# Deeper software-pipeline leads for the score and scan stages of the attention phase

A Trainium2 kernel in raw Bass, reviewed for correctness before it was run.

## The reference

~~~python
import math
import jax, jax.numpy as jnp
from jax import lax
import numpy as np
D_MODEL = 1024
BATCH = 1
SEQ = 2048
DEPTH = 1
N_MIXERS = 4
BLOCK = 128
EPS = 1e-6
SB_HEADS = 16
SB_HEAD_DIM = D_MODEL // SB_HEADS
SB_WIDTH = SB_HEADS * SB_HEAD_DIM
GM_WIDTH = 2 * D_MODEL
GM_CHUNK = 128
GM_GROUPS = 16
CV_WIDTH = 2 * D_MODEL
CV_KERNEL = 31
FX_HEADS = 16
FX_HEAD_DIM = D_MODEL // FX_HEADS
FX_WIDTH = FX_HEADS * FX_HEAD_DIM
kernel_name = "hybrid_sb_gmlp_conv_fox_trunk"
def _layer_counts():
    return [len(range(kind, DEPTH, N_MIXERS)) for kind in range(N_MIXERS)]
def rmsnorm(x, g):
    xf = x.astype(jnp.float32)
    y = xf * lax.rsqrt(jnp.mean(xf * xf, axis=-1, keepdims=True) + EPS)
    return (y * g.astype(jnp.float32)).astype(x.dtype)
def layernorm(x, g, b):
    xf = x.astype(jnp.float32)
    mu = jnp.mean(xf, axis=-1, keepdims=True)
    xc = xf - mu
    var = jnp.mean(xc * xc, axis=-1, keepdims=True)
    y = xc * lax.rsqrt(var + EPS) * g.astype(jnp.float32) + b.astype(jnp.float32)
    return y.astype(x.dtype)
def stick_breaking_attention(q, k, v):
    B, S, H, Dh = q.shape
    scale = 1.0 / math.sqrt(Dh)
    outs = []
    for t0 in range(0, S, BLOCK):
        kend = t0 + BLOCK
        z = jnp.einsum('bthd,bshd->bhts', q[:, t0:kend], k[:, :kend]).astype(jnp.float32) * scale
        t_idx = t0 + jnp.arange(BLOCK)[:, None]
        s_idx = jnp.arange(kend)[None, :]
        mask = s_idx < t_idx
        log_beta = jax.nn.log_sigmoid(z)
        log_rem = jnp.where(mask, jax.nn.log_sigmoid(-z), 0.0)
        after = lax.cumsum(log_rem, axis=3, reverse=True) - log_rem
        w = jnp.where(mask, jnp.exp(log_beta + after), 0.0)
        outs.append(jnp.einsum('bhts,bshd->bthd', w.astype(v.dtype), v[:, :kend]))
    return jnp.concatenate(outs, axis=1)
def forgetting_attention(q, k, v, log_f):
    B, S, H, Dh = q.shape
    scale = 1.0 / math.sqrt(Dh)
    cum = jnp.cumsum(log_f, axis=1).transpose(0, 2, 1)
    outs = []
    for t0 in range(0, S, BLOCK):
        kend = t0 + BLOCK
        logits = jnp.einsum('bthd,bshd->bhts', q[:, t0:kend], k[:, :kend]).astype(jnp.float32) * scale
        logits = logits + cum[:, :, t0:kend, None] - cum[:, :, None, :kend]
        t_idx = t0 + jnp.arange(BLOCK)[:, None]
        s_idx = jnp.arange(kend)[None, :]
        p = jax.nn.softmax(jnp.where(s_idx <= t_idx, logits, -jnp.inf), axis=-1)
        outs.append(jnp.einsum('bhts,bshd->bthd', p.astype(v.dtype), v[:, :kend]))
    return jnp.concatenate(outs, axis=1)
def mixer_stick_breaking(h, w_in, w_out):
    B, S, _ = h.shape
    proj = jnp.einsum('bsd,de->bse', h, w_in)
    q, k, v, g = jnp.split(proj, 4, axis=-1)
    hs = (B, S, SB_HEADS, SB_HEAD_DIM)
    o = stick_breaking_attention(q.reshape(hs), k.reshape(hs), v.reshape(hs)).reshape(B, S, SB_WIDTH)
    return jnp.einsum('bse,ed->bsd', o * jax.nn.silu(g), w_out)
def mixer_chunked_gmlp(h, w_in, v_ln_g, v_ln_b, w_s, b_s, w_out):
    B, S, _ = h.shape
    proj = jnp.einsum('bsd,de->bse', h, w_in)
    uv, g = proj[..., :2 * GM_WIDTH], proj[..., 2 * GM_WIDTH:]
    uv = jax.nn.gelu(uv)
    u, v = jnp.split(uv, 2, axis=-1)
    v = layernorm(v, v_ln_g, v_ln_b)
    tril = jnp.tril(jnp.ones((GM_CHUNK, GM_CHUNK), w_s.dtype))
    vc = v.reshape(B, S // GM_CHUNK, GM_CHUNK, GM_GROUPS, GM_WIDTH // GM_GROUPS)
    s = jnp.einsum('gts,bnsgc->bntgc', w_s * tril, vc) + b_s.T[None, None, :, :, None]
    o = u * s.reshape(B, S, GM_WIDTH)
    return jnp.einsum('bse,ed->bsd', o * jax.nn.silu(g), w_out)
def mixer_conformer_conv(h, w_in, conv_w, conv_b, ln_g, ln_b, w_out):
    proj = jnp.einsum('bsd,de->bse', h, w_in)
    a, b, g = jnp.split(proj, 3, axis=-1)
    y = a * jax.nn.sigmoid(b)
    y = lax.conv_general_dilated(
        y, conv_w[:, None, :], window_strides=(1,), padding=[(CV_KERNEL - 1, 0)],
        dimension_numbers=('NWC', 'WIO', 'NWC'), feature_group_count=CV_WIDTH) + conv_b
    y = jax.nn.silu(layernorm(y, ln_g, ln_b))
    return jnp.einsum('bse,ed->bsd', y * jax.nn.silu(g), w_out)
def mixer_forgetting(h, w_in, b_f, w_out):
    B, S, _ = h.shape
    proj = jnp.einsum('bsd,de->bse', h, w_in)
    q = proj[..., :FX_WIDTH]
    k = proj[..., FX_WIDTH:2 * FX_WIDTH]
    v = proj[..., 2 * FX_WIDTH:3 * FX_WIDTH]
    g = proj[..., 3 * FX_WIDTH:4 * FX_WIDTH]
    f_logit = proj[..., 4 * FX_WIDTH:].astype(jnp.float32) + b_f.astype(jnp.float32)
    log_f = jax.nn.log_sigmoid(f_logit)
    hs = (B, S, FX_HEADS, FX_HEAD_DIM)
    o = forgetting_attention(q.reshape(hs), k.reshape(hs), v.reshape(hs), log_f).reshape(B, S, FX_WIDTH)
    return jnp.einsum('bse,ed->bsd', o * jax.nn.silu(g), w_out)
def setup_inputs(seed: int = 0) -> dict:
    key = jax.random.key(seed)
    ks = iter(jax.random.split(key, 32))
    nA, nB, nC, nD = _layer_counts()
    f32 = jnp.float32
    def nrm(shape, scale):
        return jax.random.normal(next(ks), shape, f32) * scale
    def gain(n, width):
        return 1.0 + nrm((n, width), 0.02)
    d_in = D_MODEL ** -0.5
    return {
        "x": nrm((BATCH, SEQ, D_MODEL), 1.0),
        "a_norm": gain(nA, D_MODEL),
        "a_w_in": nrm((nA, D_MODEL, 4 * SB_WIDTH), d_in),
        "a_w_out": nrm((nA, SB_WIDTH, D_MODEL), SB_WIDTH ** -0.5),
        "b_norm": gain(nB, D_MODEL),
        "b_w_in": nrm((nB, D_MODEL, 3 * GM_WIDTH), d_in),
        "b_v_ln_g": gain(nB, GM_WIDTH),
        "b_v_ln_b": nrm((nB, GM_WIDTH), 0.02),
        "b_w_s": nrm((nB, GM_GROUPS, GM_CHUNK, GM_CHUNK), GM_CHUNK ** -0.5),
        "b_b_s": 1.0 + nrm((nB, GM_GROUPS, GM_CHUNK), 0.1),
        "b_w_out": nrm((nB, GM_WIDTH, D_MODEL), GM_WIDTH ** -0.5),
        "c_norm": gain(nC, D_MODEL),
        "c_w_in": nrm((nC, D_MODEL, 3 * CV_WIDTH), d_in),
        "c_conv_w": nrm((nC, CV_KERNEL, CV_WIDTH), CV_KERNEL ** -0.5),
        "c_conv_b": nrm((nC, CV_WIDTH), 0.02),
        "c_ln_g": gain(nC, CV_WIDTH),
        "c_ln_b": nrm((nC, CV_WIDTH), 0.02),
        "c_w_out": nrm((nC, CV_WIDTH, D_MODEL), CV_WIDTH ** -0.5),
        "d_norm": gain(nD, D_MODEL),
        "d_w_in": nrm((nD, D_MODEL, 4 * FX_WIDTH + FX_HEADS), d_in),
        "d_b_f": 3.0 + nrm((nD, FX_HEADS), 0.5),
        "d_w_out": nrm((nD, FX_WIDTH, D_MODEL), FX_WIDTH ** -0.5),
        "final_norm": 1.0 + nrm((D_MODEL,), 0.02),
    }
def reference(x, a_norm, a_w_in, a_w_out, b_norm, b_w_in, b_v_ln_g, b_v_ln_b, b_w_s, b_b_s, b_w_out,
              c_norm, c_w_in, c_conv_w, c_conv_b, c_ln_g, c_ln_b, c_w_out,
              d_norm, d_w_in, d_b_f, d_w_out, final_norm):
    for i in range(DEPTH):
        kind, j = i % N_MIXERS, i // N_MIXERS
        if kind == 0:
            x = x + mixer_stick_breaking(rmsnorm(x, a_norm[j]), a_w_in[j], a_w_out[j])
        elif kind == 1:
            x = x + mixer_chunked_gmlp(rmsnorm(x, b_norm[j]), b_w_in[j], b_v_ln_g[j], b_v_ln_b[j],
                                       b_w_s[j], b_b_s[j], b_w_out[j])
        elif kind == 2:
            x = x + mixer_conformer_conv(rmsnorm(x, c_norm[j]), c_w_in[j], c_conv_w[j], c_conv_b[j],
                                         c_ln_g[j], c_ln_b[j], c_w_out[j])
        else:
            x = x + mixer_forgetting(rmsnorm(x, d_norm[j]), d_w_in[j], d_b_f[j], d_w_out[j])
    return rmsnorm(x, final_norm)
_drawn_inputs = setup_inputs
def setup_inputs(seed=0):
    import zlib
    import numpy as np
    out = dict(_drawn_inputs(seed))
    spreads = {}
    factors = {'a_norm': 4.658, 'final_norm': 2.825}
    for name, (base, spread) in spreads.items():
        noise = np.random.default_rng([zlib.crc32(name.encode()), seed]).standard_normal(out[name].shape)
        drawn = base * np.exp(spread * noise) if base else spread * noise
        out[name] = __import__('jax').numpy.asarray(drawn.astype(out[name].dtype))
    for name, factor in factors.items():
        out[name] = (out[name] * factor).astype(out[name].dtype)
    return out
~~~

## The kernel before

This version passed the check below.

Parts that the change does not touch are left out, as marked.

~~~python
import concourse.bass as bass
from concourse import mybir
from contextlib import ExitStack
F32 = mybir.dt.float32
F32R = mybir.dt.float32r
BF16 = mybir.dt.bfloat16
ALU = mybir.AluOpType
ACT = mybir.ActivationFunctionType
P = 128
S = 2048
D = 1024
H = 16
DH = D // H
KT = D // P
NB = S // P
CH = 512
NC = S // CH
CB = CH // P
EPS = 1e-6
Z_SCALE = DH ** -0.5
F32_BYTES = 4
TILE = KT * P * F32_BYTES
HEAD = S * F32_BYTES
TOP = 229344
AT_W_HI = TOP - TILE
AT_W_LO = TOP - 2 * TILE
AT_KL = AT_W_LO - 3 * HEAD // NC
AT_KH = AT_KL - HEAD
AT_Q = AT_KH - HEAD
AT_DV = AT_Q - HEAD
AT_SPARE = AT_DV - HEAD
# ... lines 32 to 50 left out
CHAIN = 5
def phase_norm_and_v(nc, x, xT, a_norm, w_v, w_qkg, v_dram, hT_hi, hT_lo, ident, raw, xT_row, s_tile, s_vout, s_zout,
                     tile0_hi, tile0_lo):
    with ExitStack() as ctx:
        def sb(name, shape, dt):
            return ctx.enter_context(nc.sbuf_tensor(name, shape, dt))
        def pb(name):
            return ctx.enter_context(nc.psum_tensor(name, [P, CH], F32))
        def sem(name):
            return ctx.enter_context(nc.semaphore(name))
# ... lines 61 to 97 left out
        QW = KT // 2
# ... lines 99 to 342 left out
def phase_qkg(nc, w_qkg, v_dram, qk_hi, qk_lo, g_dram, dv_dram, hT_hi, hT_lo, raw, scale_row, s_wraw, s_vout,
              s_zout, tile0_hi, tile0_lo, head0, s_chunk, dv_head0, s_dv0, s_out):
    with ExitStack() as ctx:
        def sb(name, shape, dt):
            return ctx.enter_context(nc.sbuf_tensor(name, shape, dt))
        def sem(name):
            return ctx.enter_context(nc.semaphore(name))
# ... lines 350 to 356 left out
        dv = place(nc, "dv_parts", [P, H, 2, DH], F32R, AT_KH)
        pp = [[ctx.enter_context(nc.psum_tensor(f"proj_ps{p}{c}", [P, CH], F32)) for c in range(NC)] for p in range(2)]
        s_whi1 = sem("tile1_hi_ready")
        s_wlo1 = sem("tile1_lo_ready")
        s_whi = sem("w_hi_ready")
        s_wlo = sem("w_lo_ready")
        s_pp = sem("projection_ready")
        s_scaled = sem("projection_scaled")
        s_ohi = sem("out_hi_ready")
        s_olo = sem("out_lo_ready")
        s_passed = sem("waits_passed_qkg")
        s_va = sem("v_loaded")
        s_dif = sem("dv_ready")
        s_dhi = sem("dv_hi_ready")
        s_dlo = sem("dv_lo_ready")
        s_dout = sem("dv_stored")
        NT = 3 * KT
        NQK = 2 * KT
        with nc.Block() as block:
            @block.sync
            def _(sp):
                sp.dma_start(w_raw[:, 0, :, :], w_qkg[2]).then_inc(s_wraw[0], 16)
                sp.wait_ge(s_zout, 16)
                for p in range(2):
                    sp.wait_ge(s_vout[p], 16 * NB)
                sp.dma_start(va[:], v_dram[0:P, :]).then_inc(s_va, 16)
                sp.dma_start(vb[:], v_dram[1:P + 1, :]).then_inc(s_va, 16)
                def load_dv(t):
                    sp.dma_start(va[:], v_dram[bass.ds(t * P, P), :]).then_inc(s_va, 16)
                    sp.dma_start(vb[:], v_dram[bass.ds(t * P + 1, P), :]).then_inc(s_va, 16)
                def store_dv(t):
                    sp.wait_ge(s_dlo, t + 1)
                    pass_waits(sp, s_passed)
                    sp.dma_start(dv_dram[:, :, t, :].rearrange("h p n -> p h n"),
                                 as_f32(dv[:]).rearrange("p h a n -> p h (a n)")).then_inc(s_dout, 16)
                def load(t, p, first=False):
                    if first:
                        sp.wait_ge(s_wlo1, 1)
                    else:
                        sp.wait_ge(s_wlo, t - 1)
                    sp.dma_start(w_raw[:, p, :, :], w_qkg[t + 2]).then_inc(s_wraw[p], 16)
                def half_ready(t, h):
                    sp.wait_ge(s_olo, NC * t + NC // 2 * (h + 1))
                    return slice(h * S // 2, (h + 1) * S // 2)
                def store(t):
                    rows = bass.ds(t * P, P)
                    for h in range(2):
                        cols = half_ready(t, h)
                        sp.dma_start(qk_hi[rows, cols], out_hi[h][:].rearrange("p c n -> p (c n)")).then_inc(s_out[h], 16)
                        sp.dma_start(qk_lo[rows, cols], out_lo[h][:].rearrange("p c n -> p (c n)")).then_inc(s_out[h], 16)
                def store_gate(t):
                    for h in range(2):
                        cols = half_ready(t, h)
                        sp.dma_start(g_dram[bass.ds((t - NQK) * P, P), cols],
                                     out_lo[h][:].rearrange("p c n -> p (c n)")).then_inc(s_out[h], 16)
                for p in range(2):
                    if p == 1:
                        load(p, p, True)
                    store_dv(p)
                    load_dv(p + 1)
                    store(p)
                with sp.Fori(1, NQK // 2 - 1) as i:
                    for p in range(2):
                        load(2 * i + p, p)
                        store_dv(2 * i + p)
                        load_dv(2 * i + p + 1)
                        store(2 * i + p)
                for p in range(2):
                    load(NQK - 2 + p, p)
                    store_dv(NQK - 2 + p)
                    if p == 0:
                        load_dv(NQK - 1)
                    store(NQK - 2 + p)
                for p in range(2):
                    load(NQK + p, p)
                for h in range(2):
                    sp.wait_ge(s_out[h], 32 * NQK)
                sp.wait_ge(s_dout, 16 * NB)
                for j in range(NC):
                    load_chunk(sp, head0, qk_hi, qk_lo, j, s_chunk[j], with_lo=j < NC - 1)
                sp.dma_start(as_f32(dv_head0[:]), dv_dram[0]).then_inc(s_dv0, 16)
                for p in range(2):
                    store_gate(NQK + p)
                with sp.Fori(NQK // 2 + 1, NT // 2 - 1) as i:
                    for p in range(2):
                        load(2 * i + p, p)
                        store_gate(2 * i + p)
                for p in range(2):
                    store_gate(NT - 2 + p)
            @block.gpsimd
            def _(pool):
                def split(t, p):
                    pool.wait_ge(s_wraw[p], 8 * (t - p) + 16)
                    pool.wait_ge(s_pp, NC * (t - 1))
                    pass_waits(pool, s_passed)
                    nc.gpsimd.tensor_copy(w_hi[p][:], w_raw[:, p, :, :]).then_inc(s_whi, 1)
                    pool.wait_ge(s_whi, t - 1)
                    nc.gpsimd.tensor_tensor(w_lo[p][:], w_raw[:, p, :, :], as_f32(w_hi[p][:]), ALU.subtract).then_inc(s_wlo, 1)
                with pool.Fori(1, NT // 2) as i:
                    for p in range(2):
                        split(2 * i + p, p)
            @block.tensor
            def _(pe):
                def tile(t, p, first):
                    if not first:
                        pe.wait_ge(s_wlo, t - 1)
                    elif p == 1:
                        pe.wait_ge(s_wlo1, 1)
                    for c in range(NC):
                        if not first:
                            pe.wait_ge(s_scaled, NC * (t - 2) + c + 1)
                        cols = slice(c * CH, (c + 1) * CH)
                        for k in range(KT):
                            for n, (a, b) in enumerate(((w_hi, hT_hi), (w_hi, hT_lo), (w_lo, hT_hi))):
                                last = nc.tensor.matmul(pp[p][c][:], a[p][:, k, :], b[:, k, cols],
                                                        start=(k == 0 and n == 0), stop=(k == KT - 1 and n == 2))
                        last.then_inc(s_pp, 1)
                for p in range(2):
                    tile(p, p, True)
                with pe.Fori(1, NT // 2) as i:
                    for p in range(2):
                        tile(2 * i + p, p, False)
            @block.scalar
            def _(act):
                def tile_hi(t, func):
                    for c in range(NC):
                        h, n = c // (NC // 2), c % (NC // 2)
                        act.wait_ge(s_scaled, NC * t + c + 1)
                        out = out_hi[h][:, n, :]
                        nc.scalar.activation(out.bitcast(F32R) if func == ACT.Copy else out, out_lo[h][:, n, :],
                                             func).then_inc(s_ohi, 1)
                def dv_hi_of(t, first=False):
                    act.wait_ge(s_dif, t + 1)
                    if not first:
                        act.wait_ge(s_dout, 16 * t)
                    nc.scalar.activation(dv[:, :, 0, :], va[:].rearrange("p (h n) -> p h n", h=H),
                                         ACT.Copy).then_inc(s_dhi, 1)
                act.wait_ge(s_wraw[1], 16)
                nc.scalar.activation(w_hi[1][:], w_raw[:, 1, :, :], ACT.Copy).then_inc(s_whi1, 1)
                for p in range(2):
                    dv_hi_of(p, first=(p == 0))
                    tile_hi(p, ACT.Copy)
                with act.Fori(1, NQK // 2) as i:
                    for p in range(2):
                        dv_hi_of(2 * i + p)
                        tile_hi(2 * i + p, ACT.Copy)
                with act.Fori(NQK // 2, NT // 2) as i:
                    for p in range(2):
                        tile_hi(2 * i + p, ACT.Sigmoid)
            @block.vector
            def _(dve):
                def dv_lo(t):
                    dve.wait_ge(s_dhi, t + 1)
                    nc.vector.tensor_tensor(dv[:, :, 1, :], va[:].rearrange("p (h n) -> p h n", h=H),
                                            as_f32(dv[:, :, 0, :]), ALU.subtract).then_inc(s_dlo, 1)
                def dif(t):
                    dve.wait_ge(s_va, 32 * (t + 1))
                    nc.vector.tensor_tensor(va[:], vb[:], va[:], ALU.subtract).then_inc(s_dif, 1)
                def tile_lo(t, p, op, stores):
                    def second(c):
                        h, n = c // (NC // 2), c % (NC // 2)
                        dve.wait_ge(s_ohi, NC * t + c + 1)
                        nc.vector.tensor_tensor(out_lo[h][:, n, :], out_lo[h][:, n, :], out_hi[h][:, n, :], op).then_inc(s_olo, 1)
                    for c in range(NC):
                        h, n = c // (NC // 2), c % (NC // 2)
                        if stores is not None and n == 0:
                            dve.wait_ge(s_out[h], stores)
                        dve.wait_ge(s_pp, NC * t + c + 1)
                        nc.vector.tensor_tensor(out_lo[h][:, n, :], pp[p][c][:], scale_row[:, c * CH:(c + 1) * CH],
                                                ALU.mult).then_inc(s_scaled, 1)
                        second(c)
                dve.wait_ge(s_whi1, 1)
                nc.vector.tensor_tensor(w_lo[1][:], w_raw[:, 1, :, :], as_f32(w_hi[1][:]), ALU.subtract).then_inc(s_wlo1, 1)
                for p in range(2):
                    dif(p)
                    dv_lo(p)
                    tile_lo(p, p, ALU.subtract, 32 * p if p else None)
                with dve.Fori(1, NQK // 2) as i:
                    for p in range(2):
                        dif(2 * i + p)
                        dv_lo(2 * i + p)
                        tile_lo(2 * i + p, p, ALU.subtract, 64 * i + 32 * p)
                with dve.Fori(NQK // 2, NT // 2) as i:
                    for p in range(2):
                        tile_lo(2 * i + p, p, ALU.mult, 16 * (2 * i + p) + 16 * NQK)
def load_chunk(sp, head, qk_hi, qk_lo, j, loaded, with_hi=True, with_lo=True):
    q_t, kh_t, kl_t = head
    cols = slice(j * CH, (j + 1) * CH)
    for half in range(2):
        rows = slice(half * DH, (half + 1) * DH)
        if with_hi:
            sp.dma_start(as_f32(q_t[rows, cols]), (qk_hi, qk_lo)[half][0:DH, cols]).then_inc(loaded, 16)
            sp.dma_start(as_f32(kh_t[rows, cols]), qk_hi[D:D + DH, cols]).then_inc(loaded, 16)
        if with_lo:
            sp.dma_start(as_f32(kl_t[rows, cols]), qk_lo[D:D + DH, cols]).then_inc(loaded, 16)
def head_steps():
    return [(c, j, r) for c in range(NC) for j in range(c, NC) for r in range(CB)]
STEPS = head_steps()
HS = len(STEPS)
PAIR = 2 * HS
LEAD_SCORES = 9
LEAD_SCAN = 6
LEAD_TURN = 3
RU, RZ, RT, RO = 4, 2, 4, 2
def phase_attention(nc, qk_hi, qk_lo, v_dram, dv_dram, g_dram, w_out, o_hi, o_lo, wo_hi, wo_lo, ident, vT, head0,
                    s_chunk, dv_head0, s_dv, s_gout, s_oout, first_hi, first_lo, gate1, s_gate1):
    with ExitStack() as ctx:
        def sb(name, shape, dt):
            return ctx.enter_context(nc.sbuf_tensor(name, shape, dt))
        def pb(name):
            return ctx.enter_context(nc.psum_tensor(name, [P, CH], F32))
        def sem(name):
            return ctx.enter_context(nc.semaphore(name))
        q_t = [head0[0], sb("q_parts1", [P, S], F32R)]
        kh_t = [head0[1], sb("k_hi_twice1", [P, S], F32R)]
        kl_t = [head0[2], sb("k_lo_twice1", [P, S], F32R)]
        dv_t = [dv_head0, sb("dv_head1", [P, NB, P], F32R)]
        v_first = place(nc, "v_first_rows", [NB, D], F32, AT_SPARE)
        og_hi = place(nc, "first_o_hi", [P, KT, GT], F32, AT_KL)
        og_lo = place(nc, "first_o_lo", [P, KT, GT], F32, AT_DV)
        gate = place(nc, "first_gate", [P, KT, GT], F32, AT_SPARE)
        u_t = [[sb(f"u{n}_{r}", [P, CH], F32) for r in range(CB)] for n in range(RU)]
        rt_hi = [sb(f"r_turned_hi{n}", [P, CH], F32R) for n in range(RT)]
        rt_lo = [sb(f"r_turned_lo{n}", [P, CH], F32R) for n in range(RT)]
        o_st = [sb(f"o_stage{n}", [P, CH], F32) for n in range(RO)]
        wo_raw = place(nc, "w_out_raw", [P, D], F32, TOP - TILE)
        unbroken = sb("unbroken", [P, CH], F32)
        z_ps = [pb(f"z_ps{n}") for n in range(RZ)]
        t_ps = [pb(f"turn_ps{n}") for n in range(RT)]
        o_ps = [pb(f"o_ps{n}") for n in range(RO)]
        s_qk = [sem(f"qk_loaded{p}") for p in range(2)]
        s_const = sem("constants_ready")
        s_z = sem("scores_ready")
        s_u = sem("u_ready")
        s_r = sem("scan_ready")
        s_t = sem("turned")
        s_hi = sem("r_hi_ready")
        s_lo = sem("r_lo_ready")
        s_o = sem("o_ready")
        s_ost = sem("o_evacuated")
        s_vfirst = sem("v_first_loaded")
        s_vturned = sem("v_first_turned")
        s_vT = sem("v_first_ready")
        s_group = [sem(f"first_group_part_loaded{n}") for n in range(2)]
        s_gated = sem("first_group_steps")
        s_passed = sem("waits_passed_attention")
        s_woraw = sem("w_out_raw_loaded")
        s_wohi = sem("w_out_hi_ready")
        s_wolo = sem("w_out_lo_ready")
        NLOAD = 6 * 16
        def score_cols(m):
            c, j, r = STEPS[m % HS]
            return r * P if j == c else 0
        def sigma_block(m):
            c, j, r = STEPS[m % HS]
            return CB - 1 - r if j == c else r
        def turn_width(m):
            c, j, r = STEPS[m % HS]
            return (sigma_block(m) + 1) * P if j == c else CH
        with nc.Block() as block:
            @block.sync
            def _(sp):
                def load(h, p):
                    rows = bass.ds(h * DH, DH)
                    krows = bass.ds(h * DH + D, DH)
                    for half in range(2):
                        part = slice(half * DH, (half + 1) * DH)
                        sp.dma_start(as_f32(q_t[p][part, :]), (qk_hi, qk_lo)[half][rows, :]).then_inc(s_qk[p], 16)
                        sp.dma_start(as_f32(kh_t[p][part, :]), qk_hi[krows, :]).then_inc(s_qk[p], 16)
                        sp.dma_start(as_f32(kl_t[p][part, :]), qk_lo[krows, :]).then_inc(s_qk[p], 16)
                def load_v(h, p):
                    sp.dma_start(as_f32(dv_t[p][:]), dv_dram[h]).then_inc(s_dv[p], 16)
                load_chunk(sp, head0, qk_hi, qk_lo, NC - 1, s_chunk[NC - 1], with_hi=False)
                for h in range(2):
                    sp.wait_ge(s_gout[h], 32 * 2 * KT + 16 * KT)
                sp.dma_start(v_first[:], v_dram[0:S, :].rearrange("(b p) n -> b p n", p=P)[:, 0, :]).then_inc(s_vfirst, 16)
                load(1, 1)
                load_v(1, 1)
                sp.dma_start(gate1[:], g_dram.rearrange("(k p) t -> p k t", p=P)[:, :, GT:2 * GT]).then_inc(s_gate1, 16)
                def store(pairs, g):
                    c, p = g % NC, g // NC
                    sp.wait_ge(s_ost, NC * 2 * pairs + g + 1)
                    pass_waits(sp, s_passed)
                    rows = bass.ds((2 * pairs + p) * DH, DH)
                    sp.dma_start(o_hi[rows, c * CH:(c + 1) * CH], o_st[c % RO][0:DH, :]).then_inc(s_oout[c % RO], 16)
                    sp.dma_start(o_lo[rows, c * CH:(c + 1) * CH], o_st[c % RO][DH:P, :]).then_inc(s_oout[c % RO], 16)
                with sp.Fori(0, H // 2 - 1) as i:
                    for p in range(2):
                        for c in range(NC):
                            store(i, NC * p + c)
                        load(2 * i + 2 + p, p)
                        load_v(2 * i + 2 + p, p)
                def load_group(part, rows):
                    k = slice(rows.start // P, rows.stop // P)
                    for tile, src in ((gate, g_dram), (og_hi, o_hi), (og_lo, o_lo)):
                        sp.dma_start(tile[:, k, :], src[rows, 0:GT].rearrange("(k p) t -> p k t", p=P)).then_inc(s_group[part], 16)
                for g in range(2 * NC):
                    store(H // 2 - 1, g)
                    if g == NC - 1:
                        for n in range(2):
                            sp.wait_ge(s_oout[n], 32 * (H - 1) * NC // 2)
                        load_group(0, slice(0, (KT - 1) * P))
                    if g == NC:
                        sp.wait_ge(s_oout[0], 32 * ((H - 1) * NC // 2 + 1))
                        load_group(1, slice((KT - 1) * P, D))
            @block.gpsimd
            def _(pool):
                nc.gpsimd.memset(unbroken[:], 1.0).then_inc(s_const, 1)
                pool.wait_ge(s_const, 1)
                nc.gpsimd.affine_select(out=unbroken[:], in_=unbroken[:], compare_op=ALU.is_ge, fill=0.0, base=0,
                                        pattern=[[-1, CH]], channel_multiplier=1).then_inc(s_const, 1)
                for k in range(KT):
                    if k:
                        pool.wait_ge(s_wolo, k)
                    pool.dma_start(wo_raw[:], w_out[k * P:(k + 1) * P, :]).then_inc(s_woraw, 16)
                    pool.wait_ge(s_woraw, 16 * (k + 1))
                    nc.gpsimd.tensor_copy(wo_hi[:, k, :], wo_raw[:]).then_inc(s_wohi, 1)
                    pool.wait_ge(s_wohi, k + 1)
                    nc.gpsimd.tensor_tensor(wo_lo[:, k, :], wo_raw[:], as_f32(wo_hi[:, k, :]), ALU.subtract).then_inc(s_wolo, 1)
                done = 0
                def link(ins):
                    nonlocal done
                    done += 1
                    ins.then_inc(s_gated, 1)
                    pool.wait_ge(s_gated, done)
                pool.wait_ge(s_vT, 1)
                for part, k in enumerate((slice(0, KT - 1), slice(KT - 1, KT))):
                    pool.wait_ge(s_group[part], 48)
                    link(nc.gpsimd.tensor_tensor(og_hi[:, k, :], og_hi[:, k, :], og_lo[:, k, :], ALU.add))
                    blocks = og_hi[:, k, :].rearrange("p k (b t) -> p k b t", t=P)
                    start_v = vT[:, k, 0:GB].unsqueeze(3).to_broadcast([P, k.stop - k.start, GB, P])
                    link(nc.gpsimd.tensor_tensor(blocks, blocks, start_v, ALU.add))
                    link(nc.gpsimd.tensor_tensor(og_hi[:, k, :], og_hi[:, k, :], gate[:, k, :], ALU.mult))
                    link(nc.gpsimd.tensor_copy(first_hi[:, k, :], og_hi[:, k, :]))
                    link(nc.gpsimd.tensor_tensor(first_lo[:, k, :], og_hi[:, k, :], as_f32(first_hi[:, k, :]), ALU.subtract))
            def over_pairs(eng, body):
                body(0, True, False)
                with eng.Fori(1, H // 2 - 1) as i:
                    body(i * PAIR, False, False)
                body((H // 2 - 1) * PAIR, False, True)
            @block.tensor
            def _(pe):
                def scores(at, m):
                    p, (c, j, r) = (m // HS) % 2, STEPS[m % HS]
                    lo = score_cols(m)
                    tau = slice(c * CH + r * P, c * CH + (r + 1) * P)
                    sig = slice(j * CH + lo, (j + 1) * CH)
                    out = z_ps[m % RZ][:, 0:CH - lo]
                    nc.tensor.matmul(out, q_t[p][:, tau], kh_t[p][:, sig], start=True, stop=False)
                    nc.tensor.matmul(out, q_t[p][:, tau], kl_t[p][:, sig], start=False, stop=True).then_inc(s_z, 1)
                def scores_waits(at, m, first):
                    p = (m // HS) % 2
                    if first and m < NC * CB:
                        if m % CB == 0:
                            pe.wait_ge(s_chunk[m // CB], NLOAD)
                    elif m % HS == 0:
                        pe.wait_ge(s_qk[p], NLOAD * (at // PAIR + m // PAIR + p))
                    pe.wait_ge(s_u, at + m - RZ + 1)
                def turn(m):
                    c, j, _ = STEPS[m % HS]
                    r = sigma_block(m)
                    unit = (m // CB) % RU
                    for t in range(turn_width(m) // P):
                        lo = t * P if j == c else 0
                        last = nc.tensor.transpose(t_ps[m % RT][:, t * P:(t + 1) * P],
                                                   u_t[unit][t][:, r * P - lo:(r + 1) * P - lo], ident[:])
                    last.then_inc(s_t, 1)
                def scans_for(m):
                    return m - m % CB + CB
                def weigh(m):
                    p, (c, j, r) = (m // HS) % 2, STEPS[m % HS]
                    w = turn_width(m)
                    out = o_ps[c % RO]
                    begin, end = j == c and r == 0, j == NC - 1 and r == CB - 1
                    weights = dv_t[p][:, j * CB + sigma_block(m), :]
                    nc.tensor.matmul(out[:, 0:w], weights, rt_hi[m % RT][:, 0:w], start=begin, stop=False)
                    last = nc.tensor.matmul(out[:, 0:w], weights, rt_lo[m % RT][:, 0:w], start=False, stop=end)
                    if end:
                        last.then_inc(s_o, 1)
                for m in range(LEAD_SCORES):
                    if m % CB == 0:
                        pe.wait_ge(s_chunk[m // CB], NLOAD)
                    if m >= RZ:
                        pe.wait_ge(s_u, m - RZ + 1)
                    scores(0, m)
                for m in range(LEAD_TURN):
                    pe.wait_ge(s_r, scans_for(m))
                    turn(m)
                pe.wait_ge(s_vfirst, 16)
                for k in range(KT):
                    last = nc.tensor.transpose(o_ps[1][:, k * NB:(k + 1) * NB], v_first[:, k * P:(k + 1) * P], ident[0:NB, 0:NB])
                last.then_inc(s_vturned, 1)
                def pair(at, first, last):
                    for n in range(PAIR):
                        if n % HS == 0:
                            pe.wait_ge(s_dv[n // HS], 16 * (at // PAIR + 1))
                        if n + LEAD_SCORES < PAIR or not last:
                            scores_waits(at, n + LEAD_SCORES, first)
                            scores(at, n + LEAD_SCORES)
                        if n + LEAD_TURN < PAIR or not last:
                            pe.wait_ge(s_r, at + scans_for(n + LEAD_TURN))
                            turn(n + LEAD_TURN)
# ... lines 759 to 762 left out
            def _(act):
# ... lines 764 to 775 left out
                def empty(at, g, first):
# ... lines 777 to 780 left out
                    nc.scalar.activation(o_st[c % RO][:], o_ps[c % RO][:], ACT.Copy).then_inc(s_ost, 1)
                for m in range(LEAD_SCAN):
                    stick(0, m)
                for m in range(LEAD_TURN):
                    stick(0, m + LEAD_SCAN)
                    hi(0, m)
                act.wait_ge(s_vturned, 1)
                nc.scalar.activation(vT[:].rearrange("p k b -> p (k b)"), o_ps[1][:, 0:KT * NB], ACT.Copy).then_inc(s_vT, 1)
                def pair(at, first, last):
                    for m in range(LEAD_TURN, PAIR + LEAD_TURN):
                        if m + LEAD_SCAN < PAIR or not last:
                            stick(at, m + LEAD_SCAN)
                        done = chunk_end(m - LEAD_TURN)
                        if done is not None:
# ... lines 795 to 799 left out
            def _(dve):
# ... lines 801 to 816 left out
                dve.wait_ge(s_const, 2)
                for m in range(LEAD_SCAN):
                    scan(0, m)
                def pair(at, first, last):
                    for m in range(PAIR):
                        if m + LEAD_SCAN < PAIR or not last:
                            scan(at, m + LEAD_SCAN)
                        lo(at, m)
                over_pairs(dve, pair)
GB = 2
GT = GB * P
def phase_output(nc, x, final_norm, o_hi, o_lo, g_dram, out, wo_hi, wo_lo, vT, s_oout, first_hi, first_lo, gate1, s_gate1):
    with ExitStack() as ctx:
        def sb(name, shape, dt):
            return ctx.enter_context(nc.sbuf_tensor(name, shape, dt))
        def sem(name):
            return ctx.enter_context(nc.semaphore(name))
        NG = S // GT
# ... lines 835 to 844 left out
        yp = [[[ctx.enter_context(nc.psum_tensor(f"y_ps{p}{b}{f}", [P, CH], F32)) for f in range(2)]
# ... lines 846 to 1020 left out
def stick_breaking_layer(nc, x, xT, a_norm, w_v, w_qkg, w_out, final_norm, out):
    def scratch(name, shape, dt):
        return nc.dram_tensor(name, shape, dt, kind="Internal").ap()
# ... lines 1024 to 1030 left out
    with ExitStack() as ctx:
        def sem(name):
            return ctx.enter_context(nc.semaphore(name))
        ident = ctx.enter_context(nc.sbuf_tensor("ident", [P, P], F32))
# ... lines 1035 to 1050 left out
        with ExitStack() as projections:
            hT_hi = projections.enter_context(nc.sbuf_tensor("hT_hi", [P, KT, S], F32R))
            hT_lo = projections.enter_context(nc.sbuf_tensor("hT_lo", [P, KT, S], F32R))
            raw = projections.enter_context(nc.sbuf_tensor("w_raw", [P, 2, D], F32))
            xT_row = projections.enter_context(nc.sbuf_tensor("x_T_then_scale_row", [P, 2, D], F32))
# ... lines 1056 to 1060 left out
        vT = ctx.enter_context(nc.sbuf_tensor("v_first_T", [P, KT, NB], F32))
        wo_hi = ctx.enter_context(nc.sbuf_tensor("wo_hi", [P, KT, D], F32R))
        wo_lo = ctx.enter_context(nc.sbuf_tensor("wo_lo", [P, KT, D], F32R))
# ... lines 1064 to 1066 left out
def kernel(**inputs):
# ... lines 1068 to 1084 left out
    args = [nc.dram_tensor(name, a.shape, mybir.dt.from_np(a.dtype), kind="ExternalInput").ap() for name, a in arrays.items()]
    out = nc.dram_tensor("out", (S, D), F32, kind="ExternalOutput").ap()
# ... lines 1087 to 1090 left out
~~~

## The change

The attention phase is a software pipeline over 40 steps per head: scores on the tensor engine, sigmoid on the scalar engine, scan on the vector engine, then a transpose, a hi/lo split and the weighted sum. The change issues scores 11 steps ahead of the weighing instead of 9, and sigmoid and scan 8 steps ahead instead of 6. More finished scans should then stand ready when a group of four is transposed, so the tensor engine waits less. The buffer rings (`RU, RZ, RT, RO = 4, 2, 4, 2`) stay as they are.

~~~diff
--- before.py
+++ after.py
@@ -553,10 +553,10 @@
     return [(c, j, r) for c in range(NC) for j in range(c, NC) for r in range(CB)]
 STEPS = head_steps()
 HS = len(STEPS)
 PAIR = 2 * HS
-LEAD_SCORES = 9
-LEAD_SCAN = 6
+LEAD_SCORES = 11
+LEAD_SCAN = 8
 LEAD_TURN = 3
 RU, RZ, RT, RO = 4, 2, 4, 2
 def phase_attention(nc, qk_hi, qk_lo, v_dram, dv_dram, g_dram, w_out, o_hi, o_lo, wo_hi, wo_lo, ident, vT, head0,
                     s_chunk, dv_head0, s_dv, s_gout, s_oout, first_hi, first_lo, gate1, s_gate1):
~~~

## The check

The check is the build for the chip, then a run in the instruction-level simulator with its race detector on. The run must end, and the outputs must be finite and agree with the reference within bounds. The ways it can end:

A. it passes
B. a data race: two accesses to the same memory (SBUF, PSUM or DRAM) that nothing orders, a PSUM bank conflict among them
C. a semaphore race: a wait that different increments can meet, or an increment or clear that is not ordered with a wait and can change what the wait sees
D. deadlock or hang: instructions wait on each other for ever, whether the build finds the cycle, the simulator stops, or the run times out
E. NaN or inf turns up in an output or on the way
F. wrong values: finite, but they differ from the reference by more than the check allows
G. a read of memory that was never written or still holds another tile's data, or an access out of bounds
H. the build refuses the kernel: no space, an operand or instruction that the hardware rules do not allow, or a check of the builder such as low-precision accumulation
I. the chip stops the program with an error

## The review, before the run

Only `LEAD_SCORES` and `LEAD_SCAN` change, so the questions are whether the rings still cover the distance, whether a wait cycle appears, and whether the counts still close. The bodies of `stick`, `hi`, `scan` and `lo` are left out, so slot safety is argued from issue order and the waits that the data flow needs.

**u ring (least trusted).** `u_t` has RU*CB = 16 tiles. `stick(M)` overwrites the tile of step M-16. Its old readers are the four turns of that group, the last at most M-13, and `scan(M-12)`, assumed to take its starting state from the previous unit's last column.
- In the ACT loop `stick(at, m + LEAD_SCAN)` at trip m follows `hi(m-1)`, so `stick(M)` now follows `hi(M-9)`.
- `hi(M-9)` reads a turned tile, so it needs `turn(M-9)`. Tensor work completes in order, so all turns up to M-13 are done.
- `turn(M-9)` itself waited `s_r` for `scans_for(M-9)`, at least M-8 scans, so `scan(M-12)` is done.
- By this argument a scan lead of up to 11 is safe even if `stick` has no wait of its own for the slot. Eight is inside that.

**z ring.** `scores(m)` reuses the bank of m-2 and waits `s_u >= at + m - RZ + 1`, which means `stick(m-2)` has read it. This does not depend on the lead.

**Prologue deadlock.** PE issues scores 0..10 before any turn. `scores(10)` waits `s_u >= 9`, that is `stick(8)`. ACT issues sticks 0..7, then `stick(0, m + LEAD_SCAN)` with m = 0, which is `stick(8)`, before `hi(0, 0)`. So PE gets through. A score lead of 12 would need `stick(9)`, which sits behind `hi(0)` and so behind a turn not yet issued. The difference of three between the leads is the limit, and the change keeps it.

**Steady state.**
- `scores(n+11)` needs `stick(n+9)`, ACT trip n+1, behind `hi(n)`. That needs `turn(n)`, issued at PE trip n-3.
- Any evacuation ahead of it in ACT order needs at most `weigh(n-2)`, already issued.
- `turn(n+3)` needs scans up to n+6 at worst. DVE reaches `scan(n+6)` at trip n-2, behind `lo(n-3)`, and its scores are already issued.
- `weigh(n)` needs `lo(n)`, behind `scan(n+8)`, which needs `scores(n+8)`. PE has issued up to n+11.

No cycle appears.

**Counts.** Scores cover 0..10 in the prologue and 11..90 in a pair that is not last. Sticks cover 0..10, then 11..90. Scans cover 0..7, then 8..87. The next pair starts 80 later at exactly the next step. The last pair stops through `< PAIR or not last`. Each stage runs every step once. PAIR/CB = 20 is a multiple of RU, and 80 is a multiple of RZ and RT, so slot numbers agree across pairs.

**Loads.** The prologue still waits for chunks 0, 1 and 2 at m = 0, 4, 8. Step 12 waits for `s_chunk[3]`, now at n = 1; its last part is the first two DMAs of this phase's sync program and depends on nothing here. Step 40 waits for `s_qk[1]` at n = 29. In later pairs that load follows the previous pair's stores, whose last `weigh` is 30 trips back. Step 80 waits at n = 69 for a load that follows the evacuation of step 39. Reloading q and k waits for `s_ost`, after every score of that head.

**Unaffected.** `t_ps` and `rt_*` depend on LEAD_TURN = 3 and RT = 4. `turn(m)` comes after `weigh(m-4)`, which must consume `lo(m-4)`. For `o_ps`, evacuation comes three trips after a chunk ends, and the next use of the bank is at least five steps after that end. The borrowed `o_ps[1]` is read before any later `hi`, long before `weigh(16)`. Allocation is unchanged, with all eight PSUM banks in use.

**Same-engine scan chain.** Scans 4 and 5, which continue scans 0 and 1, were already in the old prologue. Scans 6 and 7 are the same kind of step, so the hidden ordering has to cover them.

**Numerics.** Each step does the same arithmetic, and accumulation order within `o_ps` is unchanged.

Chances: A 93%, B 3%, C 0.5%, D 2%, E 0.3%, F 0.5%, G 0.3%, H 0.3%, I 0.1%.

Forecast: A

## The result

The version passed the check.

## An earlier try

An earlier version of this change deadlocked:

~~~text
DeadlockException: Deadlock detected!
simulate(): machine quiescent with 53 timeline(s) still parked — deadlock:
  core 0 I-2156: parked on SemWait { wait: SyncWait { sync_type: semaphore, id: 173, ant_name: Some("o_evacuated"), wait_mode: sem_ge_reg, wait_value: None, wait_reg: Some("SP_tmp_2153") }, receive_overhead_ns: 0 }
  core 0 I-2387: parked on SemWait { wait: SyncWait { sync_type: semaphore, id: 176, ant_name: Some("v_first_ready"), wait_mode: sem_ge_imm, wait_value: Some(1), wait_reg: None }, receive_overhead_ns: 8 }
  core 0 I-2440: parked on DeviceAcquire { device: Engine { engine: PE, component: WAIT_STAGE }, role: OTHER, parts: DeviceParts { mask: 65535, mode: 0 } }
  core 0 I-2440: parked on SemWait { wait: SyncWait { sync_type: semaphore, id: 167, ant_name: Some("u_ready"), wait_mode: sem_ge_imm, wait_value: Some(8), wait_reg: None }, receive_overhead_ns: 29 }
  core 0 I-2441: parked on DeviceAcquire { device: Engine { engine: PE, component: WAIT_STAGE }, role: OTHER, parts: DeviceParts { mask: 65535, mode: 0 } }
  core 0 I-2443: parked on DeviceAcquire { device: Engine { engine: PE, component: WAIT_STAGE }, role: OTHER, parts: DeviceParts { mask: 65535, mode: 0 } }
[cut]
~~~

From that version to this one:

~~~diff
--- before.py
+++ after.py
@@ -548,20 +548,20 @@
             sp.dma_start(as_f32(q_t[rows, cols]), (qk_hi, qk_lo)[half][0:DH, cols]).then_inc(loaded, 16)
             sp.dma_start(as_f32(kh_t[rows, cols]), qk_hi[D:D + DH, cols]).then_inc(loaded, 16)
         if with_lo:
             sp.dma_start(as_f32(kl_t[rows, cols]), qk_lo[D:D + DH, cols]).then_inc(loaded, 16)
 def head_steps():
     return [(c, j, r) for c in range(NC) for j in range(c, NC) for r in range(CB)]
 STEPS = head_steps()
 HS = len(STEPS)
 PAIR = 2 * HS
-LEAD_SCORES = 10
-LEAD_SCAN = 6
+LEAD_SCORES = 11
+LEAD_SCAN = 8
 LEAD_TURN = 3
 RU, RZ, RT, RO = 4, 2, 4, 2
 def phase_attention(nc, qk_hi, qk_lo, v_dram, dv_dram, g_dram, w_out, o_hi, o_lo, wo_hi, wo_lo, ident, vT, head0,
                     s_chunk, dv_head0, s_dv, s_gout, s_oout, first_hi, first_lo, gate1, s_gate1):
     with ExitStack() as ctx:
         def sb(name, shape, dt):
             return ctx.enter_context(nc.sbuf_tensor(name, shape, dt))
         def pb(name):
             return ctx.enter_context(nc.psum_tensor(name, [P, CH], F32))
~~~

## Why

The change moves two numbers, so the run had to decide two things: whether the prologue can still start, and whether the rings of unchanged size still cover the longer distance.

**The prologue, which an earlier try broke.**
- On the tensor engine, `for m in range(LEAD_SCORES)` issues all leading scores before the first `turn(m)`. From m = 2 on, each waits with `pe.wait_ge(s_u, m - RZ + 1)`, because `z_ps` has only RZ = 2 banks.
- On the scalar engine, the order is `stick(0, m)` for `range(LEAD_SCAN)`, then `stick(0, m + LEAD_SCAN)` followed by `hi(0, m)`. Before `hi(0, 0)` it can therefore finish LEAD_SCAN + 1 sticks.
- The body of `hi` is left out. It splits the turned tile, so it must come after `turn(0)`.
- The last leading score waits for LEAD_SCORES - RZ sticks. The prologue can finish only if LEAD_SCORES - RZ <= LEAD_SCAN + 1, so the difference between the leads may be at most 3.

The kernel before has 9 and 6: 7 sticks needed, 7 available. This version has 11 and 8: 9 needed, 9 available. Both passed.

The earlier try had 10 and 6: 8 needed, 7 available. Its waiter was `scores(0, 9)`, at the wait for `s_u` to reach 8. Its holder was the eighth stick, `stick(0, 7)`, which stands after `hi(0, 0)`. That needs `turn(0)`, which stands after `scores(0, 9)` on the tensor engine.

The tool message agrees. A wait on `u_ready` with `wait_value: Some(8)` is parked together with the engine PE. On the tensor engine the value 8 occurs only at m = 9 of the prologue, because the first pair's waits begin at 9 for that lead. The waits on `v_first_ready` and `o_evacuated` lie downstream: both semaphores are raised by scalar instructions after `hi(0, 0)`. The printed list is cut, so the scalar engine's own parked line is not seen.

**The steady loop.** `scores(at, n + 11)` needs `stick(n + 9)`, which stands behind `hi(n)` on the scalar engine. `turn(n)` was issued three tensor trips earlier, because `turn(n + LEAD_TURN)` runs ahead. The loop has slack here that the prologue lacks.

**The u ring.** `u_t` holds RU * CB = 16 tiles. `stick(M)` takes the tile of step M - 16, whose group is last turned at step M - 13 at the latest. In scalar order `stick(M)` follows `hi(M - 9)`, hence `turn(M - 9)`, hence all earlier turns. The race detector was on and reported nothing. A much larger LEAD_SCAN would use up this margin; not run.

**Loads.** The scores now reach step 12 at n = 1. The wait `pe.wait_ge(s_chunk[m // CB], NLOAD)` still guards it. Chunk 3 gets four DMAs in the earlier phase and two from the first call on the sync queue here: 6 * 16 = 96 = `NLOAD`.

**Not settled.** The bodies of `stick`, `hi`, `scan` and `lo` are left out, so it is open whether `stick` has its own slot wait. Leads of 12 and 8 were not run. Nothing shown says whether the deeper lead is faster.

## On a chip

The pass is a simulator run with the race detector on. The Trainium skill's page "PSUM — Partial Sum Buffer" says that two engines in one bank and quadrant at once raise an error on the chip, so the semaphores around `z_ps`, `t_ps` and `o_ps` must hold under real timing too. Nothing shown is a chip run, and the gain in time is unmeasured.

## The review in hindsight

The forecast was right. The deciding step was the count in the prologue: `scores(10)` needs `stick(8)`, which is issued before `hi(0, 0)`, and "The difference of three between the leads is the limit, and the change keeps it." The earlier try, with a difference of four, deadlocked at the wait that this count predicts.

One weighting is open to question. The review called the u ring the least trusted place, though its own figures left room there (a lead of 8 against a limit of 11). The prologue sat exactly at its limit with no slack, and that is where the earlier try stopped. The limit of 11 also rests on an assumed read by `scan`, which the review said openly.

## What to carry to other kernels

When the leads of a software pipeline change, write the prologue of each engine in code order and count: how many results the last leading step waits for, and how many the other engine can give before its first instruction that needs something back. Here that gave lead difference <= 3: differences of three passed and a difference of four deadlocked. Check the prologue apart from the steady loop, since the loop may have slack that the prologue lacks. Then compare the new distance with every ring that kept its size.
